# A change to a kernel

A Trainium2 kernel in raw Bass. Each change is traced through the code before it is run; then its result is given, and at the end why.

## The inputs

From the reference program:

~~~python
D_MODEL = 1024
BATCH = 1
SEQ = 256
DEPTH = 2
CHUNK = 64
GLA_HEADS = 4
GLA_DK = 64
GLA_DV = 128
GLA_RANK = 16
GLA_TAU = 16.0
RET_HEADS = 4
RET_DK = 128
RET_DV = 128
ROPE_BASE = 10000.0
D_FF = 2816
N_EXPERTS = 8
TOP_K = 2
D_FF_EXPERT = 1408
EPS = 1e-6
GLA_QK = GLA_HEADS * GLA_DK
GLA_V = GLA_HEADS * GLA_DV
RET_QK = RET_HEADS * RET_DK
RET_V = RET_HEADS * RET_DV
MIX_WIDTH = GLA_V + RET_V
IN_SPLITS = (GLA_QK, GLA_QK, GLA_V, GLA_V, GLA_RANK, RET_QK, RET_QK, RET_V, RET_V)
IN_WIDTH = sum(IN_SPLITS)
N_DENSE = (DEPTH + 1) // 2
N_MOE = DEPTH // 2
F32 = jnp.float32
CTX_LEN = 256
GRID_W = 64
MLA_HEADS = 8
QK_NOPE_DIM = 64
QK_ROPE_DIM = 32
QK_HEAD_DIM = QK_NOPE_DIM + QK_ROPE_DIM
V_HEAD_DIM = 64
Q_LORA_RANK = 256
KV_LORA_RANK = 128
MLA_OUT = MLA_HEADS * V_HEAD_DIM
CONV_DIM = 512
CONV_K = 3
D_IN = Q_LORA_RANK + KV_LORA_RANK + QK_ROPE_DIM + 3 * CONV_DIM
KV_COL_START = Q_LORA_RANK
KV_COL_END = Q_LORA_RANK + KV_LORA_RANK + QK_ROPE_DIM
N_MOD = 9
def setup_inputs(seed=0):
    out = dict(first_inputs(seed))
    for name, value in second_inputs(seed + 1).items():
        if name != "x":
            out[name + "_2"] = value
    return out
def setup_inputs(seed=0):
    import zlib
    import numpy as np
    out = dict(_drawn_inputs(seed))
    spreads = {}
    factors = {'norm_mix_g': 3.209,
     'norm_ffn_g': 2.944,
     'gla_b_alpha': 4.683,
     'gla_norm_g': 8.0,
     'ret_gn_g': 4.386,
     'ret_gn_b': 4.281,
     'ctx_2': 3.833,
     'b_ada_2': 3.21,
     'q_norm_w_2': 8.0,
     'kv_norm_w_2': 8.0}
    for name, (base, spread) in spreads.items():
        noise = np.random.default_rng([zlib.crc32(name.encode()), seed]).standard_normal(out[name].shape)
        drawn = base * np.exp(spread * noise) if base else spread * noise
        out[name] = __import__('jax').numpy.asarray(drawn.astype(out[name].dtype))
    for name, factor in factors.items():
        out[name] = (out[name] * factor).astype(out[name].dtype)
    return out
~~~

## The kernel

This version passes the check below. Parts that the changes do not touch are left out, as marked.

~~~python
import math
from contextlib import ExitStack
import numpy as np
import concourse.bass as bass
from concourse import mybir
F32 = mybir.dt.float32
F32R = mybir.dt.float32r
I32 = mybir.dt.int32
U32 = mybir.dt.uint32
ALU = mybir.AluOpType
ACT = mybir.ActivationFunctionType
AX = mybir.AxisListType
P = 128
D = 1024
KT = D // P
SEQ = 256
# ... lines 17 to 28 left out
D_FF = 2816
EXPERTS = 8
# ... lines 31 to 39 left out
ATTN_SCALE = 1.0 / math.sqrt(QK)
MOE = "ffn1.1"
MOE_BLOCKS = (2 * SEQ - EXPERTS) // P + EXPERTS
# ... lines 43 to 47 left out
MASK, GAP, BLOCKED, DIAGONAL, SLOTS, GATES = 1, 2, 3, 4, 5, 6
# ... lines 49 to 110 left out
def program(nc, a, out):
    ctx = ExitStack()
    with ctx:
# ... lines 114 to 117 left out
        def at(name, words, shape, dt=F32, where=None):
            if where is None:
                where = used[0]
                used[0] += -(-words // 8) * 8
                assert used[0] <= arena_words, (name, used[0], arena_words)
            return nc.alloc_sbuf_tensor_at(name, shape, dt, offset=arena_start + 4 * where), where
        X, _ = at("residual", 4096, [P, KT, 512])
        RING, ring_at = at("ring", 2048, [P, 4, 512])
        HN, hn_at = at("hn_split", 8192, [P, 8192], F32R)
        G, g_at = at("hidden_split", 2 * GT * 512, [P, 2 * GT * 512], F32R)
        RAW, _ = at("weights_raw", 3 * 2816, [P, 3, 2816])
        WS, ws_at = at("weights_split", 6 * FFN_GROUP, [P, 3, 2, FFN_GROUP], F32R)
        AH, ah_at = at("ada_halves", 3 * 1024, [P, 2, 4, 3 * P])
        AROW, _ = at("ada_rows", 384, [P, 3 * P])
        TAB, _ = at("tables", TABLE_W, [P, TABLE_W])
        MX, mx_at = at("mix_extra", 2048, [P, 2048])
        COLS, _ = at("vector_columns", PACKS * P, [P, PACKS * P])
        MOD1, _ = at("mod_first", 96, [P, 96])
        MOD2, _ = at("mod_second", 288, [P, 144, 2])
        COND1, _ = at("cond_first", 8, [P, KT])
        COND2, _ = at("cond_second", 16, [P, KT, 2])
        TRIG, trig_at = at("trig", 512, [P, 2, SEQ])
        CONDP1, _ = at("cond_first_padded", KT * 32, [P, KT, 32], F32, g_at + 2 * GT * 512 - 256)
        CONDP2, _ = at("cond_second_padded", KT * 32, [P, KT, 32], F32, trig_at)
        RS, _ = at("rstd", 512, [P, 512])
        AB, _ = at("norm_scale", 16, [P, KT, 2])
        HG, _ = at("half_gate", 16, [P, KT, 2])
        WAL, _ = at("w_alpha", 512, [16, DEPTH, 256])
        ROUT, _ = at("router_w", 64, [P, KT, EXPERTS])
        SMALL, _ = at("small", 96, [P, 96])
        IDX, _ = at("expert_index", 16, [P, 2, EXPERTS], U32)
        BLOCK_EXPERT, _ = at("block_expert", 16, [P, MOE_BLOCKS], I32)
        BLOCKS, _ = at("block_tables", 2 * MOE_BLOCKS, [P, 2 * MOE_BLOCKS])
        PACK, _ = at("vector_rows", 512, [P, PACKS, P], F32, mx_at)
        AF = [at(f"ada_first{i}", KT * D, [P, KT, D], F32, w)[0] for i, w in enumerate((hn_at, g_at))]
        TOKX, _ = at("token_rows", 2048, [P, 2, D], F32, g_at + KT * D)
        TOKC, _ = at("context_rows", 2048, [P, 2, D], F32, g_at + 4096)
        ROWF = [at(f"first_rows{i}", 512, [P, 512], F32, w)[0] for i, w in enumerate((trig_at, mx_at + 1280))]
        POSI, _ = at("positions", 256, [1, SEQ], I32, mx_at + 512)
        POSF, _ = at("positions_float", 256, [1, SEQ], F32, mx_at + 768)
        ANG, _ = at("angles", 768, [P, 3, SEQ], F32, mx_at + 1024)
        QT, _ = at("gla_q", 512, [P, 2, SEQ], F32, g_at)
        KG, _ = at("gla_k", 512, [P, 2, SEQ], F32, g_at + 512)
        VG, _ = at("gla_v", 1024, [P, 2, 512], F32, g_at + 1024)
        RG_G, _ = at("gla_gate", 1024, [P, 4, SEQ], F32, g_at + 2048)
        RQ, _ = at("ret_q", 1024, [P, 4, SEQ], F32, g_at + 3072)
        RK, _ = at("ret_k", 1024, [P, 4, SEQ], F32, g_at + 4096)
        RV, _ = at("ret_v", 1024, [P, 2, 512], F32, g_at + 5120)
        RG_R, _ = at("ret_gate", 1024, [P, 4, SEQ], F32, g_at + 6144)
        GA, _ = at("gla_rank", 256, [16, SEQ], F32, g_at + 7168)
        GD, _ = at("gla_decay", 3584, [P, 7, 512], F32, g_at + 7424)
        QF, _ = at("gla_products", 2048, [P, 4, 512], F32, hn_at + 2048)
        KD, _ = at("gla_key_decayed", 1024, [P, 2, 512], F32, hn_at + 6144)
        SG, _ = at("gla_state", 768, [P, 3, 2, P], F32, hn_at + 7168)
        SC, _ = at("gla_scores", 1024, [P, 8, P], F32, mx_at)
        KR, _ = at("ret_key_rows", 1024, [P, 2, 4, P], F32, mx_at + 1024)
        QD, _ = at("ret_q_decayed", 1024, [P, 4, SEQ], F32, g_at)
        SR, _ = at("ret_scores", 1024, [P, 2, 4, P], F32, g_at + 6144)
        OG, _ = at("gla_out", 1024, [P, 4, SEQ], F32, g_at + 8448)
        OR, _ = at("ret_out", 1024, [P, 4, SEQ], F32, g_at + 9472)
        SR2 = [at(f"ret_state{i}", 512, [P, 4, P], F32, g_at + w)[0] for i, w in enumerate((2048, 2560, 10496))]
        MIXG, _ = at("gla_split", 2048, [P, 2, 4, SEQ], F32R, g_at)
        MIXR, _ = at("ret_split", 2048, [P, 2, 4, SEQ], F32R, g_at + 3072)
        SQO, _ = at("out_squares", 1024, [P, 1024], F32, ring_at)
        RTO, _ = at("out_rstd", 1024, [P, 8, P], F32, ring_at + 1024)
        HROW, _ = at("token_rows_split", 4096, [P, 2, 2, D], F32R, hn_at)
        XB = [at(f"block_split{i}", 2048, [P, 2, KT, P], F32R, hn_at + 4096 + 2048 * i)[0] for i in range(2)]
        W2R, _ = at("expert_down", W2_PAIRS * 2 * D, [P, W2_PAIRS, 2, D], F32, g_at)
        HID, _ = at("block_hidden", FFN_GROUP, [P, FFN_GROUP], F32, g_at + W2_PAIRS * 2 * D)
        HIDT, _ = at("block_hidden_turned", FFN_GROUP, [P, GT, P], F32, g_at + W2_PAIRS * 2 * D + FFN_GROUP)
        RTAB, _ = at("route_tables", 2 * P, [P, 2 * P], F32, trig_at + 256)
        YS, _ = at("block_out_split", 2048, [P, 2, D], F32R, mx_at)
# ... lines 190 to 196 stand in the diff
        UP = [at(f"conv_in{i}", 516, [P, 2, 258], F32, ah_at + 1544 * i + 1024)[0] for i in range(2)]
        CQ, _ = at("latents", 1536, [P, 3, 512], F32, g_at + 6160)
        CNQ, _ = at("q_latent_split", 2048, [P, 2, 2, 512], F32R, ring_at)
        CNK, _ = at("kv_latent_split", 1024, [P, 2, 512], F32R, g_at + 10240)
        KPE, _ = at("rope_key", 512, [QK, 512], F32, mx_at)
        CY, _ = at("conv_out", 1024, [P, 2, 512], F32, mx_at + 512)
        CV = [CY[:, 0, :], CY[:, 1, :], GC[0][:, :], GC[1][:, :]]
        RS2, _ = at("rstd_kv", 512, [P, 512], F32, mx_at + 1536)
        QH, _ = at("mla_q", 4096, [QK, 8, 512], F32, g_at)
        KH, _ = at("mla_k", 4096, [QK, 8, 512], F32, g_at + 4096)
        VH, _ = at("mla_v", 2048, [P, 4, 512], F32, g_at + 8192)
        PR, _ = at("mla_probs", 2048, [P, 4, 512], F32, ring_at)
        PT = [at(f"mla_probs_t{i}", 1024, [P, 2, 4, P], F32, w)[0] for i, w in enumerate((mx_at + 512, g_at + 10240))]
        DG, _ = at("mla_sum_diagonals", 512, [P, 4, P], F32, mx_at)
        XT, _ = at("final_rows", 2048, [P, 2, D], F32, g_at)
        XF, _ = at("final_columns", 2048, [P, KT, SEQ], F32, g_at + 2048)
        PS = [ctx.enter_context(nc.psum_tensor(f"bank{i}", [P, 512], F32)) for i in range(8)]
# ... lines 214 to 233 left out
        x_updated = sem("x_updated")
# ... lines 235 to 275 left out
        S = stage
# ... lines 277 to 348 left out
        def ffn_weights(name):
            i = int(name[-1])
            if name == "ffn1.0":
                gate, upw, dn = a["ffn_w1"][0], a["ffn_w3"][0], a["ffn_w2"][0]
            else:
                x = "1" if name.startswith("ffna") else "2"
                both = a[f"w_ffn{x}_in_2"][i]
                gate, upw, dn = both[:, 0:D_FF], both[:, D_FF:2 * D_FF], a[f"w_ffn{x}_out_2"][i]
# ... lines 357 to 458 left out
        def square_tile(m, T):
            return RS[:, 0:T] if m == 0 else RING[:, 2 + m % 2, 512 - T:512]
# ... lines 461 to 467 stand in the diff
        def h_tile(k):
            return RING[:, k % 4, k // 4 * 256:k // 4 * 256 + 256]
        def up_raw(n):
            return RAW[:, (MOE_B + n // 2) % 3, n % 2 * FFN_GROUP:(n % 2 + 1) * FFN_GROUP]
        def up_split(n, part):
            return WS[:, (MOE_U + n) % 3, part, :]
# ... lines 474 to 477 left out
        def _(sp):
# ... lines 479 to 483 left out
            def load_block(n):
# ... lines 485 to 488 left out
                half = kts // 2
                if half:
                    sp.dma_start(dst[:, 0:half, :], src[:, 0:half, :]).then_inc(raw_full[n % 3], 16)
                    sp.dma_start(dst[:, half:, :], src[:, half:, :]).then_inc(raw_full[n % 3], 16)
# ... lines 493 to 498 left out
            def load_ffn(name):
                turns = FFN[name][0]
                u0, n0 = PH[name]
                gate, up, down = ffn_weights(name)
                with sp.Fori(0, turns) as g:
                    for p in range(15):
# ... lines 505 to 507 left out
                        if p < GT:
                            sp.dma_start(dst[:, 0:KT, 0:P], gate[g][:, :, p * P:(p + 1) * P]).then_inc(raw_full[s], 16)
# ... lines 510 to 514 left out
            def load_experts():
# ... lines 516 to 530 left out
                sp.wait_ge(S["moe_routed"], BLOCKED)
# ... lines 532 to 550 left out
                sp.wait_ge(split_both, MOE_U + UP_UNITS * MOE_BLOCKS)
# ... lines 552 to 578 left out
        def _(pe):
# ... lines 580 to 638 left out
            def norm(stage, T):
# ... lines 640 to 642 left out
                pick = lambda t: tab("tokpick")[:, 7 - t:7 - t + tiles]
# ... lines 644 to 655 left out
            def unit_pair(u, slot, banks, x_parts, wait_k):
# ... lines 657 to 669 left out
            def ffn(name):
# ... lines 671 to 677 left out
                with pe.Fori(0, turns) as g:
                    for p in range(30):
# ... lines 680 to 689 left out
                        else:
                            m = p - 2 * GT
                            pe.wait_ge(x_updated, g * (8 * seg) + (xu + seg * (m - 1)))
# ... lines 693 to 710 left out
            def experts():
                x, x0 = ADA[MOE], XU[MOE]
# ... lines 713 to 715 left out
                        pe.wait_ge(ada_copied, x.chunks + n)
                    ada_half_rows(7, CONDP2, h)
                def ada_turned(n):
# ... lines 719 to 738 stand in the diff
                            if b:
                                pe.wait_ge(S["moe_y_split"], 2 * b)
                            else:
                                pe.wait_ge(S["moe_routed"], SLOTS)
                        pe.wait_ge(split_both, MOE_U + n + 1)
                        for c, (c0, cn) in enumerate(UP_CHUNKS):
                            ps = PS[3 * w + c][:, 0:cn]
                            xh, xl = (XB[b % 2][:, part, k, :] for part in (0, 1))
                            wh, wl = (up_split(n, part)[:, c0:c0 + cn] for part in (0, 1))
                            mm(ps, xh, wh, start=k == 0, stop=False)
                            mm(ps, xl, wh, start=False, stop=False)
                            i = mm(ps, xh, wl, start=False, stop=k == KT - 1)
                            if c == 2:
                                i.then_inc(unit_done, 1)
                            elif v == UP_UNITS - 1:
# ... lines 754 to 761 stand in the diff
                            if v == 11:
                                ada_turned(b + 1)
                def turn(b):
                    for c, (c0, cn) in enumerate(UP_CHUNKS):
# ... lines 766 to 773 stand in the diff
                            i = pe.transpose(PS[7 if c == 1 else 6][:, f * P:(f + 1) * P], HID[:, c0 + f * P:c0 + (f + 1) * P],
                                             tab("ident"))
# ... lines 776 to 791 stand in the diff
                    for f in range(GT):
                        pe.wait_ge(S["moe_hidden_copied"], 3 * b + f // 4 + 1)
                        m = DOWN_PAIRS * b + f // 2
                        pe.wait_ge(wide_full[m % W2_PAIRS], 16 * (m // W2_PAIRS + 2))
                        for h in range(2):
                            i = mm(PS[4 + h][:, :], HIDT[:, f, :], W2R[:, m % W2_PAIRS, f % 2, h * 512:(h + 1) * 512],
                                   start=f == 0, stop=f == GT - 1)
                            if h:
# ... lines 800 to 814 stand in the diff
                    for t in range(2):
                        h = h_tile(k)[:, t * P:(t + 1) * P]
# ... lines 817 to 827 left out
                pe.wait_ge(S["moe_routed"], MASK)
                mm(PS[5][:, 0:8], tab("ones"), mask(0), start=True, stop=False)
                mm(PS[5][:, 0:8], tab("ones"), mask(1), start=False, stop=True)
                mm(PS[5][:, 8:16], BEFORE, mask(0), start=True, stop=True)
                mm(PS[5][:, 16:24], tab("ones"), mask(0), start=True, stop=False)
# ... lines 833 to 847 stand in the diff
                part = lambda k, p: (MIXG, MIXR)[k // 4][:, p, k % 4, :]
                def products(m, k):
                    w = [split_view((u0 + m) % 3, p, KT, P)[:, k, :] for p in (0, 1)]
                    i = passes(PS[m % 2][:, 0:SEQ], w, [part(k, p) for p in (0, 1)], k == order[0], k == order[-1])
# ... lines 852 to 858 left out
                for m in range(2, KT):
                    pe.wait_ge(x_updated, XU[name] + m - 1)
# ... lines 861 to 863 left out
            def out_phase(name, T):
                u0, _ = PH[name]
                seg = T // 256
                for m in range(KT):
                    pe.wait_ge(x_updated, XU[name] + seg * (m - 1))
# ... lines 869 to 1183 left out
        def _(act):
# ... lines 1185 to 1189 left out
            def split(u, slot, raw, full, used):
# ... lines 1191 to 1195 left out
                act.activation(split_view(slot, 0, kts, n), raw, ACT.Copy).then_inc(split_high, 1)
# ... lines 1197 to 1204 left out
            def ahead_loop(g, name, p):
                u0, n0 = PH[name]
                b, half = p // 2, p % 2
# ... lines 1208 to 1212 left out
            def square(m, T, updated, seg=slice(None)):
                act.wait_ge(x_updated, updated)
# ... lines 1215 to 1227 left out
            def norm_high(T, scale, shift):
                for k in range(KT):
                    scaled_[0] += 1
                    act.wait_ge(scaled, scaled_[0])
                    for h in range(T // 256):
# ... lines 1233 to 1235 left out
                        x = act.activation(RING[:, k % 4, c], RING[:, k % 4, c], ACT.Identity, bias=shift(k, h),
                                           scale=scale(k, h))
# ... lines 1238 to 1244 left out
            def ffn(name):
# ... lines 1246 to 1252 left out
                with act.Fori(0, turns) as g:
                    for p in range(30):
# ... lines 1255 to 1266 left out
                        elif p < 2 * GT:
                            act.wait_ge(drained[1], g * GT + (dr[1] + f + 1))
                            act.activation(gs(0, T)[:, f, :], RING[:, 1, 0:T], ACT.Copy).then_inc(g_high, 1)
# ... lines 1270 to 1278 left out
            def ada_parts(g, x, p):
# ... lines 1280 to 1284 left out
                for c in range(x.per):
                    if p == x.use_at[2 * c + 1] + 1:
                        act.wait_ge(ada_used, x.halves(g, c, 1) + 2)
                        act.wait_ge(ada_done, x.done(g, c - 1))
                        act.activation(AROW[:, :], PS[7 - c % 2][:, 0:ADA_COLS], ACT.Copy).then_inc(ada_copied, 1)
            def experts():
                x, x0 = ADA[MOE], XU[MOE]
# ... lines 1292 to 1295 left out
                def copy_ada(n):
                    act.wait_ge(ada_used, x.halves(n, 0, 1) + 2)
                    act.wait_ge(ada_done, x.done(n, -1))
                    act.activation(AROW[:, :], PS[7][:, 0:ADA_COLS], ACT.Copy).then_inc(ada_copied, 1)
                    if n + 1 < x.n_turns:
                        load_ada(n + 1)
                def split_up(n):
                    block = MOE_B + n // 2
# ... lines 1304 to 1314 stand in the diff
                for k in range(KT):
                    scaled_[0] += 1
                    act.wait_ge(scaled, scaled_[0])
                    act.activation(h_tile(k), h_tile(k), ACT.Identity, bias=mod1(1, 3, k), scale=ab(k, 0))\
                        .then_inc(S["route_h"], 1)
                for half in range(2):
                    act.wait_ge(S["h_turned"], half + 1)
                    for t in range(2):
                        act.activation(HROW[:, 0, t, 512 * half:512 * half + 512], PS[2 * t + half][:, :], ACT.Copy)\
                            .then_inc(S["h_row_high"], 1)
                copy_ada(0)
# ... lines 1326 to 1334 stand in the diff
                            copy_ada(b + 1)
                        split_up(UP_UNITS * b + v)
# ... lines 1337 to 1339 left out
                    for c, (c0, cn) in enumerate(UP_CHUNKS):
                        act.wait_ge(S["moe_hidden_turned"], 3 * b + c + 1)
                        act.activation(HIDT[:, 4 * c:4 * c + cn // P, :].rearrange("p a b -> p (a b)"),
# ... lines 1343 to 1361 stand in the diff
                    square(m, SEQ, x0 + KT * (MOE_BLOCKS - 1) + m + 1)
                table(ACT.Sqrt)
                last_square(MOE, x0 + KT * MOE_BLOCKS)
# ... lines 1365 to 1379 left out
            for layer in range(DEPTH):
# ... lines 1381 to 1389 left out
                if layer == 0:
                    for n in range(4):
# ... lines 1392 to 1394 left out
                        act.activation(ROWF[n % 2][:, :], PS[(7, 0)[n % 2]][:, :], ACT.Copy).then_inc(first_copied, 1)
# ... lines 1396 to 1407 left out
                def decay_exp():
                    act.wait_ge(S["decay_made"], layer + 1)
                    for dst, src, s in ((0, 3, 1.0), (1, 3, -1.0), (2, 5, 1.0)):
                        act.activation(GD[:, dst, :], GD[:, src, :], ACT.Exp, scale=s / TAU).then_inc(S["decay_exp"], 1)
                def gla_keys():
                    act.wait_ge(S["gla_keys_turned"], layer + 1)
                    act.activation(KD[:, 1, :], PS[7][:, :], ACT.Copy).then_inc(S["gla_keys_copied"], 1)
                def ret_keys():
                    act.wait_ge(S["ret_keys_turned"], layer + 1)
                    for t in range(2):
                        for h in range(HEADS):
                            act.activation(KR[:, t, h, :], PS[5 + t][:, h * P:(h + 1) * P], ACT.Copy,
                                           scale=tab("ret_key")[:, h:h + 1]).then_inc(S["ret_keys_copied"], 1)
# ... lines 1421 to 1439 left out
                def roots(ready, place, at_col, signal):
                    act.wait_ge(*ready)
                    act.activation(SMALL[:, at_col:at_col + 8], PS[4][:, place:place + 8], ACT.Sqrt, bias=tab("eps"),
                                   scale=1.0 / P).then_inc(signal, 1)
                def ret_split():
                    act.wait_ge(S["ret_weighted"], 4 * (layer + 1))
                    act.activation(MIXR[:, 0, :, :], OR[:, :, :], ACT.Copy).then_inc(S["ret_high"], 1)
# ... lines 1447 to 1454 left out
                for i in range(29):
                    ahead(u0 + i, 10 ** 9)
                    if layer == 0 and 5 <= i <= 12:
                        k = i - 5
                        act.wait_ge(x_updated, 8)
# ... lines 1460 to 1464 left out
                    if layer == 0 and 0 <= c < IN_CHUNKS:
# ... lines 1466 to 1468 left out
                        if h == 1:
                            act.wait_ge(ada_done, 4 + c)
                            act.activation(AROW[:, :], PS[4][:, 0:ADA_COLS], ACT.Copy).then_inc(ada_copied, 1)
# ... lines 1472 to 1486 left out
                for h in range(HEADS):
                    act.wait_ge(S["gla_weighted"], 4 * layer + h + 1)
                    act.activation(MIXG[:, 0, h, :], OG[:, h, :], ACT.Copy).then_inc(S["gla_high"], 1)
# ... lines 1490 to 1502 left out
            for layer in range(DEPTH):
# ... lines 1504 to 1513 left out
                def conv_gate(u, i, j, dst):
# ... lines 1515 to 1517 left out
                    act.activation(dst[j % 2][:, 0:Tq], PS[i % 2][:, 0:Tq], ACT.Copy).then_inc(drained[i % 2], 1)
                for i in range(10):
                    ahead(u0 + i, 10 ** 9)
                    if i < 3:
                        act.wait_ge(unit_done, u0 + i + 1)
                        Tu = Tq if i < 2 else T
                        act.activation(CQ[:, i, 0:Tu], PS[i % 2][:, 0:Tu], ACT.Copy).then_inc(drained[i % 2], 1)
# ... lines 1525 to 1536 left out
                    if i == 8:
                        for j, Tu in ((0, Tq), (1, Tq), (2, T)):
                            act.wait_ge(S["latent_scaled"], 3 * layer + j + 1)
                            dst = CNQ[:, 0, j, 0:Tu] if j < 2 else CNK[:, 0, :]
                            act.activation(dst, CQ[:, j, 0:Tu], ACT.Copy).then_inc(S["latent_high"], 1)
# ... lines 1542 to 1548 left out
                for i in range(2):
                    ahead(u0 + i, 10 ** 9)
                    act.wait_ge(unit_done, u0 + i + 1)
                    for h in range(4):
                        act.activation(KH[0:NOPE, 4 * i + h, :], PS[h][0:NOPE, :], ACT.Copy).then_inc(drained[h], 1)
# ... lines 1554 to 1561 left out
                def conv_split(j):
                    act.wait_ge(S["conv_made"], 4 * layer + j + 1)
                    act.activation(hn(0, Tq)[:, 4 + j, :], CV[j][:, 0:Tq], ACT.Copy).then_inc(S["conv_high"], 1)
# ... lines 1565 to 1569 left out
                for n in range(len(pairs) + 2):
                    if n < len(pairs):
                        w = 512 - pairs[n][2] * P
                        for i in (2 * n, 2 * n + 1):
# ... lines 1574 to 1579 left out
                            act.activation(PR[:, q, 0:w], PS[ATT_BANKS[q]][:, 0:w], ACT.Exp, bias=SMALL[:, 4 + q:5 + q],
                                           scale=ATTN_SCALE, accum_out=SMALL[:, 8 + q:9 + q]).then_inc(S["att_exp"], 1)
                    if n in (1, 2):
                        conv_split(n + 1)
                    if 1 <= n <= len(pairs):
                        w = 512 - pairs[n - 1][2] * P
                        for i in (2 * n - 2, 2 * n - 1):
# ... lines 1587 to 1589 left out
                            act.activation(PT[n % 2 ^ 1][:, i % 2, 0:w // P, :].rearrange("p a b -> p (a b)"),
                                           PS[5 + i % 2][:, 0:w], ACT.Copy).then_inc(S["att_copied"], 1)
                    if n >= 2 and (n - 1) % per == 0:
                        j = (n - 1) // per - 1
                        act.wait_ge(S["att_done"], done + n - 1)
                        act.activation(hn(0, Tq)[:, j, :], PS[j % 2][:, 0:Tq], ACT.Copy).then_inc(S["att_high"], 1)
# ... lines 1596 to 1600 left out
            for k in range(KT):
                act.wait_ge(turned, KT + k + 1)
                act.activation(XT[:, :, k * P:(k + 1) * P], PS[2 + k % 2][:, 0:SEQ].rearrange("p (t n) -> p t n", t=2),
                               ACT.Copy).then_inc(turned_out, 1)
# ... lines 1605 to 1608 left out
        def _(dve):
            tt, ts, stt = dve.tensor_tensor, dve.tensor_scalar, dve.scalar_tensor_tensor
# ... lines 1611 to 1626 left out
            def ahead_loop(g, name, p):
                u0, n0 = PH[name]
                b, half = p // 2, p % 2
# ... lines 1630 to 1633 left out
            def add_square(m, T, ready, added):
# ... lines 1635 to 1637 left out
                tt(RS[:, 0:T], RS[:, 0:T], square_tile(m, T), ALU.add).then_inc(square_added, 1)
            def norm_rstd(T):
# ... lines 1640 to 1643 left out
                tt(RS[:, 0:T].rearrange("p (t c) -> p t c", t=n), tab("ident").unsqueeze(1).broadcast_to([P, n, P]),
                   SMALL[:, RSTD][:, 0:n].unsqueeze(2).broadcast_to([P, n, P]), ALU.mult).then_inc(diagonal_ready, 1)
# ... lines 1646 to 1659 left out
            def norm_final(dst, gain, signal, stage=None):
                dve.wait_ge(rstd_spread, norms[0])
                for k in range(KT + 1):
                    if k < KT:
                        stt(dst[:, k, 0:SEQ], X[:, k, 0:SEQ], gain(k), PS[5][:, 0:SEQ], ALU.mult, ALU.mult).then_inc(signal, 1)
# ... lines 1665 to 1667 left out
            def residual(m, s, ps, gate, prev=None):
                if prev is not None:
                    dve.wait_ge(x_updated, prev)
                c = slice(s * 256, s * 256 + 256)
                stt(X[:, m, c], ps, gate, X[:, m, c], ALU.mult, ALU.add).then_inc(x_updated, 1)
            def ffn(name, gate):
# ... lines 1674 to 1676 left out
                dr, gh, x0 = DR[name], GH_AT[name], XU[name]
# ... lines 1678 to 1680 left out
                with dve.Fori(0, turns) as g:
                    for p in range(30):
# ... lines 1683 to 1700 left out
                        if p >= 2 * GT:
# ... lines 1702 to 1706 left out
                            for s in range(seg):
                                residual(m, s, src[:, s * 256:s * 256 + 256], gate(m, s),
                                         g * (8 * seg) + (x0 + m * seg + s - KT * seg + 1))
                        if n_ada and p == 29:
                            x = ADA[name]
                            dve.wait_ge(ada_done, x.done(g, x.per - 1))
                            if name == "ffn1.0":
                                tt(MOD1[:, bass.ds(g * 24 + 48, 24)], PS[4][:, 0:24],
                                   COLS[:, bass.ds(g * 24 + (COL["ada_b"] + 48), 24)], ALU.add).then_inc(mod_ready, 1)
                            else:
                                bias = COLS[:, bass.ds(g * n_ada + (COL["b_ada_2"] + x.first), n_ada)]
                                tt(MOD2[:, bass.ds(g * n_ada + x.first, n_ada), :],
                                   PS[4][:, 0:2 * n_ada].rearrange("p (a b) -> p a b", b=2),
                                   bias.unsqueeze(2).broadcast_to([P, n_ada, 2]), ALU.add).then_inc(mod_ready, 1)
# ... lines 1721 to 1724 left out
                dve.wait_ge(x_updated, x0 + turns * KT * seg)
            def experts(gate):
                x, x0 = ADA[MOE], XU[MOE]
# ... lines 1728 to 1732 left out
                def row_low(half):
                    for t in range(2):
                        dve.wait_ge(S["h_row_high"], 2 * half + t + 1)
# ... lines 1736 to 1750 stand in the diff
                        dve.wait_ge(S["moe_placed"], b)
                    link(ts(FIRST[:, :], SLOT_ROWS[:, 0, :], row, None, ALU.is_equal))
                    stt(PLACE[b % 2][:, :], SLOT_ROWS[:, 1, :], row, FIRST[:, :], ALU.is_equal, ALU.add).then_inc(S["moe_placed"], 1)
# ... lines 1754 to 1764 stand in the diff
                    tt(MOD2[:, ADA_TILES * n:ADA_TILES * (n + 1), :], PS[6][:, 0:2 * ADA_TILES].rearrange("p (a b) -> p a b", b=2),
                       spread(bias, ADA_TILES, 2), ALU.add).then_inc(mod_ready, 1)
                pad_cond(CONDP2, COND2[:, :, :], 2)
# ... lines 1768 to 1778 left out
                for c in range(2):
                    link(tt(choice[:, 2 * c:2 * c + 2, :], repeat(tab("iota"), 2, EXPERTS),
                            index[:, :, c:c + 1].broadcast_to([P, 2, EXPERTS]), ALU.is_equal))
                tt(r(80, 8, 2), choice[:, 0:2, :], choice[:, 2:4, :], ALU.add).then_inc(S["moe_routed"], 1)
                tt(r(280, 2), top[:, :, 1], top[:, :, 0], ALU.subtract).then_inc(S["moe_routed"], 1)
# ... lines 1784 to 1786 left out
                link(stt(blocks_of, PS[5][:, 0:8], P + 0.5, blocks_of, ALU.is_gt, ALU.add))
                link(dve.tensor_tensor_scan(upto, tab("ones")[:, 0:8], blocks_of, 0.0, ALU.mult, ALU.add))
                link(ts(r(96, 8), upto, float(P), None, ALU.mult))
                link(tt(r(128, EXPERTS, MOE_BLOCKS), spread(BLOCK_AT, MOE_BLOCKS, EXPERTS),
                        repeat(r(96, 8), MOE_BLOCKS, EXPERTS), ALU.is_ge))
                link(dve.reduce_sum(r(216, MOE_BLOCKS), r(128, EXPERTS, MOE_BLOCKS), AX.X))
                ts(BLOCK_EXPERT[:, :], r(216, MOE_BLOCKS), EXPERTS - 1.0, None, ALU.min).then_inc(S["moe_routed"], 1)
                link(tt(before, upto, blocks_of, ALU.subtract))
                link(stt(slot_of, repeat(before, 2, EXPERTS), float(P), PS[5][:, 8:24].rearrange("p (t n) -> p t n", t=2),
                         ALU.mult, ALU.add))
                for c in range(2):
# ... lines 1798 to 1809 stand in the diff
                dve.tensor_copy(SLOT_ROWS[:, :, :].rearrange("p a b -> p (a b)"), PS[4][:, :]).then_inc(S["moe_routed"], 1)
                split_up(1)
                split_up(2)
                dve.wait_ge(S["router_exp"], 1)
                link(ts(r(284, 2), r(282, 2), 1.0, None, ALU.add))
                link(dve.reciprocal(r(288, 2), r(284, 2)))
                link(tt(r(290, 2), r(282, 2), r(288, 2), ALU.mult))
                inside = r(300, MOE_BLOCKS, 4)
                link(ts(inside, SLOT_IN, -0.5, None, ALU.is_gt))
                link(stt(inside, SLOT_IN, P - 0.5, inside, ALU.is_lt, ALU.mult))
                link(tt(inside, inside, spread(r(288, 4), 4, MOE_BLOCKS), ALU.mult))
                tt(GATE_IN, inside[:, 0:2, :], inside[:, 2:4, :], ALU.add).then_inc(S["moe_routed"], 1)
                dve.wait_ge(S["moe_routed"], GATES)
                for b in range(MOE_BLOCKS):
# ... lines 1824 to 1826 left out
                        add_modulation(b + 1)
                    for c, (c0, cn) in enumerate(UP_CHUNKS):
# ... lines 1829 to 1852 stand in the diff
                b = MOE_BLOCKS - 1
                for k in range(KT):
                    if k >= 2:
                        add_square(k - 1, SEQ, SQ[MOE][0] + k, SQ[MOE][1] + k - 2)
                    dve.wait_ge(S["moe_scattered"], 4 * b + k // 2 + 1)
                    residual(k, 0, PS[(2, 3, 0, 1)[k // 2]][:, k % 2 * SEQ:(k % 2 + 1) * SEQ], gate(k), x0 + KT * (b - 1) + k + 1)
                dve.wait_ge(x_updated, x0 + KT * MOE_BLOCKS)
            def out_phase(name, T, gate):
                u0, u1 = PH[name][0], ends[name][0]
                seg = T // 256
                for u in range(u0, u1):
# ... lines 1864 to 1868 left out
                    for s in range(seg):
                        residual(m, s, PS[(0 if name[:4] == "out1" else 2) + m % 2][:, s * 256:s * 256 + 256], gate(m, s))
                dve.wait_ge(x_updated, XU[name] + KT * seg)
# ... lines 1872 to 1878 left out
            def token_columns(banks, at_token, done):
                for b in range(4):
                    dve.wait_ge(turned, done + b + 1)
                    dve.tensor_copy(X[:, 2 * b:2 * b + 2, at_token:at_token + SEQ],
                                    PS[banks[b]][:, :].rearrange("p (k t) -> p k t", k=2)).then_inc(x_updated, 1)
# ... lines 1884 to 1893 left out
            tt(MOD1[:, 0:16], PS[4][:, ADA_COLS:ADA_COLS + 16], col("ada_b", 0, 16), ALU.add).then_inc(mod_ready, 1)
# ... lines 1895 to 1913 left out
            for layer in range(DEPTH):
# ... lines 1915 to 1928 left out
                def gate_abs():
# ... lines 1930 to 1935 left out
                    stt(GD[:, 5, :], GD[:, 4, :], -1.0, GD[:, 4, :], ALU.mult, ALU.max).then_inc(S["gate_abs"], 1)
                def decay():
# ... lines 1938 to 1942 left out
                    tt(GD[:, 5, :].rearrange("p (c t) -> p c t", t=CHUNK), b[:, :, CHUNK - 1:CHUNK].broadcast_to([P, 8, CHUNK]),
                       b, ALU.subtract).then_inc(S["decay_made"], 1)
                def gla_products():
# ... lines 1946 to 1950 left out
                    stt(QF[:, 0, :], q, s, GD[:, 0, :], ALU.mult, ALU.mult).then_inc(S["gla_products"], 1)
                    tt(QF[:, 1, :], k, GD[:, 1, :], ALU.mult).then_inc(S["gla_products"], 1)
                    stt(QF[:, 2, :], q, s, GD[:, 1, :], ALU.mult, ALU.mult).then_inc(S["gla_products"], 1)
# ... lines 1954 to 2031 left out
                def ret_centre():
                    dve.wait_ge(S["ret_means"], layer + 1)
                    for j in range(2):
                        o = OR[:, 2 * j:2 * j + 2, :].rearrange("p a b -> p (a b)")
                        stt(o, PS[5 + j][:, :], -1.0 / P, o, ALU.mult, ALU.add).then_inc(S["ret_centred"], 1)
# ... lines 2037 to 2258 left out
def kernel(**inputs):
# ... lines 2260 to 2265 left out
    pick = np.zeros((EXPERTS, EXPERTS, P), np.float32)
    pick[np.arange(EXPERTS), np.arange(EXPERTS)] = 1.0
# ... lines 2268 to 2274 left out
~~~

## The check

Each version is built for the chip and then run in the instruction-level simulator with its race detector on. The run must end, and the outputs must be finite and agree with the reference within bounds. A version can fail by a data race, a semaphore race, a deadlock, NaN or inf, wrong values, a read of memory that it has not written, or a refusal by the build. The simulator fills memory that was never written with NaN and refuses most reads of bytes that still belong to an earlier tile.

## Change 1, to the kernel above

~~~diff
--- before.py
+++ after.py
@@ -190,7 +190,7 @@
         ROUTE, _ = at("routing", 512, [P, 512], F32, mx_at)
         SLOT_ROWS, _ = at("slot_rows", 512, [P, 2, SEQ], F32, ring_at)
         PLACE = [at(f"block_place{i}", 256, [P, SEQ], F32R, ring_at + 512 + 256 * i)[0] for i in range(2)]
-        PICK = [at(f"block_pick{i}", 256, [P, 2, P], F32R, ring_at + 1024 + 256 * i)[0] for i in range(2)]
+        PICK, _ = at("block_pick", 512, [P, 2, 2 * P], F32R, ring_at + 1024)
         FIRST, _ = at("first_choice_place", 256, [P, SEQ], F32, ring_at + 1536)
         GB = [at(f"conv_gate_b{i}", 512, [P, 512], F32, ah_at + 1544 * i)[0] for i in range(2)]
         GC = [at(f"conv_gate_c{i}", 512, [P, 512], F32, ah_at + 1544 * i + 512)[0] for i in range(2)]
@@ -461,7 +461,7 @@
         ROOT, RSTD, DUMMY = slice(80, 84), slice(84, 88), slice(88, 89)
         SLOT_IN = SMALL[:, 0:4 * MOE_BLOCKS].rearrange("p (c b) -> p c b", c=4)
         GATE_IN = SMALL[:, 4 * MOE_BLOCKS:6 * MOE_BLOCKS].rearrange("p (t b) -> p t b", t=2)
-        SLOT_GATE = SMALL[:, 6 * MOE_BLOCKS:6 * MOE_BLOCKS + 2]
+        SLOT_GATE = SMALL[:, 6 * MOE_BLOCKS:6 * MOE_BLOCKS + 4]
         BEFORE, SLOT_NUMBER = RTAB[:, 0:P], RTAB[:, P:2 * P]
         BLOCK_AT, BLOCK_ROW = BLOCKS[:, 0:MOE_BLOCKS], BLOCKS[:, MOE_BLOCKS:2 * MOE_BLOCKS]
         MOE_U, MOE_B = PH[MOE]
@@ -719,20 +719,26 @@
                     pe.wait_ge(ada_copied, x.chunks + n + 1)
                     pe.wait_ge(mod_ready, x.mods + n)
                     ada_columns(0, AROW, ADA_TILES, 2, 6)
-                def gather(b):
-                    pe.wait_ge(S["moe_picked"], 2 * (b + 1))
-                    for half in range(2):
-                        for k in range(4 * half, 4 * half + 4):
-                            for n in range(4):
-                                t, part = n // 2, n % 2
-                                i = mm(PS[half][:, k % 4 * P:(k % 4 + 1) * P], HROW[:, part, t, k * P:(k + 1) * P],
-                                       PICK[b % 2][:, t, :], start=n == 0, stop=n == 3)
-                        i.then_inc(S["moe_gathered"], 1)
+                def gather(b, n):
+                    pe.wait_ge(S["moe_picked"], b + n)
+                    for k in range(KT):
+                        for i in range(4):
+                            t, part = i // 2, i % 2
+                            x = mm(PS[k // 2 if n == 2 else k // 4][:, k % (4 // n) * n * P:(k % (4 // n) + 1) * n * P],
+                                   HROW[:, part, t, k * P:(k + 1) * P], PICK[:, t, 0:n * P], start=i == 0, stop=i == 3)
+                        if k % 4 == 3:
+                            x.then_inc(S["moe_gathered"], 1)
+                def slot_gates(b, n):
+                    for i in range(n):
+                        for t in range(2):
+                            x = mm(PS[7][:, i:i + 1], PICK[:, t, i * P:(i + 1) * P].bitcast(F32), GATE_IN[:, t, b + i:b + i + 1],
+                                   start=t == 0, stop=t == 1)
+                    x.then_inc(S["moe_gate_sum"], 1)
                 def up(b):
                     for v in range(UP_UNITS):
                         n, k, w = UP_UNITS * b + v, v // 2, v % 2
                         if v == 0:
-                            pe.wait_ge(S["moe_x_split"], 2 * (b + 1))
+                            pe.wait_ge(S["moe_x_split"], 2 + (b + 1) // 2 * 4)
                             if b > 1:
                                 pe.wait_ge(x_updated, x0 + KT * (b - 1))
                         if v == 1:
@@ -754,8 +760,7 @@
                                 i.then_inc(S["moe_up_part"], 1)
                         if b + 1 < x.n_turns:
                             if v == 1:
-                                if b:
-                                    pe.wait_ge(S["moe_gate_copied"], b)
+                                pe.wait_ge(S["moe_gate_copied"], (b + 1) // 2 + 1)
                                 ada_rows(b + 1, 0)
                             if v == 6:
                                 ada_rows(b + 1, 1)
@@ -766,8 +771,8 @@
                         pe.wait_ge(S["moe_hidden"], 3 * b + c + 1)
                         if c == 0 and b < x.n_turns:
                             pe.wait_ge(mod_ready, x.mods + min(b + 2, x.n_turns))
-                        if c == 1 and b:
-                            pe.wait_ge(S["moe_gate_copied"], b)
+                        if c == 1:
+                            pe.wait_ge(S["moe_gate_copied"], (b + 1) // 2 + 1)
                         if c == 2:
                             pe.wait_ge(S["moe_hidden_copied"], 3 * b + 1)
                         for f in range(cn // P):
@@ -776,16 +781,14 @@
                         i.then_inc(S["moe_hidden_turned"], 1)
                         if c == 0 and b:
                             pe.wait_ge(S["moe_silu"], 3 * b + 3)
-                            scatter(b - 1, (2, 3, 2, 3))
-                def scatter(b, banks):
+                            scatter(b - 1)
+                def scatter(b):
                     pe.wait_ge(S["moe_y_split"], 2 * (b + 1))
                     pe.wait_ge(S["moe_placed"], b + 1)
                     for q in range(4):
-                        if q >= 2 and banks[q] == banks[q - 2]:
-                            pe.wait_ge(x_updated, x0 + KT * b + 2 * (q - 1))
                         for k in (2 * q, 2 * q + 1):
                             for part in range(2):
-                                i = mm(PS[banks[q]][:, k % 2 * SEQ:(k % 2 + 1) * SEQ], YS[:, part, k * P:(k + 1) * P],
+                                i = mm(PS[(2, 3, 0, 1)[q]][:, k % 2 * SEQ:(k % 2 + 1) * SEQ], YS[:, part, k * P:(k + 1) * P],
                                        PLACE[b % 2][:, :], start=part == 0, stop=part == 1)
                         i.then_inc(S["moe_scattered"], 1)
                 def down(b):
@@ -800,15 +803,11 @@
                                 i.then_inc(S["moe_down"], 1)
                             elif f == GT - 1:
                                 i.then_inc(S["moe_y_part"], 1)
-                        if f == 4:
-                            if b == 0:
-                                pe.wait_ge(S["moe_routed"], GATES)
-                            for t in range(2):
-                                i = mm(PS[7][:, 0:1], PICK[b % 2][:, t, :].bitcast(F32), GATE_IN[:, t, b:b + 1],
-                                       start=t == 0, stop=t == 1)
-                            i.then_inc(S["moe_gate_sum"], 1)
-                        if f == 5 and b + 1 < MOE_BLOCKS:
-                            gather(b + 1)
+                        if f == 5 and b % 2 == 0 and b + 1 < MOE_BLOCKS:
+                            if b:
+                                pe.wait_ge(x_updated, x0 + KT * b)
+                            gather(b + 1, 2)
+                            slot_gates(b + 1, 2)
                 pe.wait_ge(small_loaded, 32)
                 for k in range(KT):
                     pe.wait_ge(S["route_h"], k + 1)
@@ -833,15 +832,17 @@
                 mm(PS[5][:, 16:24], BEFORE, mask(1), start=False, stop=True).then_inc(S["moe_products"], 1)
                 ada_turned(0)
                 pe.wait_ge(S["h_row_split"], 4)
-                gather(0)
+                gather(0, 1)
                 pe.wait_ge(S["moe_routed"], DIAGONAL)
                 mm(PS[4][:, 0:SEQ], tab("ones"), RS[:, 0:SEQ], start=True, stop=True)
                 mm(PS[4][:, SEQ:512], tab("ones"), FIRST[:, :], start=True, stop=True).then_inc(S["moe_products"], 1)
+                pe.wait_ge(S["moe_routed"], GATES)
+                slot_gates(0, 1)
                 for b in range(MOE_BLOCKS):
                     up(b)
                     turn(b)
                     down(b)
-                scatter(MOE_BLOCKS - 1, (2, 3, 0, 1))
+                scatter(MOE_BLOCKS - 1)
             def out1(name, layer):
                 u0, _ = PH[name]
                 order = (4, 5, 6, 7, 0, 1, 2, 3)
@@ -1304,11 +1305,19 @@
                     act.wait_ge(raw_full[block % 3], 32 * (block // 3 + 1))
                     act.wait_ge(unit_done, MOE_U + n - 2)
                     act.activation(up_split(n, 0), up_raw(n), ACT.Copy).then_inc(split_high, 1)
-                def block_high(b):
+                def block_high(b, n):
                     for half in range(2):
-                        act.wait_ge(S["moe_gathered"], 2 * b + half + 1)
-                        act.activation(XB[b % 2][:, 0, 4 * half:4 * half + 4, :].rearrange("p a b -> p (a b)"),
-                                       PS[half][:, :], ACT.Copy).then_inc(S["moe_x_high"], 1)
+                        act.wait_ge(S["moe_gathered"], (b + n) // 2 * 2 + half + 1)
+                        for bank in ((half,) if n == 1 else (2 * half, 2 * half + 1)):
+                            for i in range(n):
+                                act.activation(XB[(b + i) % 2][:, 0, 4 // n * bank:4 // n * (bank + 1), :],
+                                               PS[bank][:, :].rearrange("p (k i s) -> p k i s", i=n, s=P)[:, :, i, :], ACT.Copy)\
+                                    .then_inc(S["moe_x_high"], 1)
+                def slot_gates(b, n):
+                    act.wait_ge(S["moe_gate_sum"], (b + n) // 2 + 1)
+                    for i in range(n):
+                        x = act.activation(SLOT_GATE[:, (b + i) % 4:(b + i) % 4 + 1], PS[7][:, i:i + 1], ACT.Copy)
+                    x.then_inc(S["moe_gate_copied"], 1)
                 act.dma_start(RTAB[:, :], a["tables"][:, TABLE_W:TABLE_W + ROUTE_W]).then_inc(route_loaded, 16)
                 act.dma_start(BLOCKS[:, :], a["tables"][:, TABLE_W + ROUTE_W:]).then_inc(route_loaded, 16)
                 load_ada(0)
@@ -1326,9 +1335,10 @@
                 act.wait_ge(S["moe_routed"], GAP)
                 act.activation(ROUTE[:, 282:284], ROUTE[:, 280:282], ACT.Exp).then_inc(S["router_exp"], 1)
                 table(ACT.Silu)
-                block_high(0)
+                block_high(0, 1)
                 for n in range(3):
                     split_up(n)
+                slot_gates(0, 1)
                 for b in range(MOE_BLOCKS):
                     for v in range(3, UP_UNITS):
                         if v == 11 and b + 1 < x.n_turns:
@@ -1343,19 +1353,19 @@
                                        PS[7 if c == 1 else 6][:, 0:cn], ACT.Copy).then_inc(S["moe_hidden_copied"], 1)
                     if b + 1 < MOE_BLOCKS:
                         split_up(UP_UNITS * (b + 1))
-                    act.wait_ge(S["moe_gate_sum"], b + 1)
-                    act.activation(SLOT_GATE[:, b % 2:b % 2 + 1], PS[7][:, 0:1], ACT.Copy).then_inc(S["moe_gate_copied"], 1)
                     if b + 1 < MOE_BLOCKS:
-                        block_high(b + 1)
+                        if b % 2 == 0:
+                            block_high(b + 1, 2)
+                            slot_gates(b + 1, 2)
                         split_up(UP_UNITS * (b + 1) + 1)
                         split_up(UP_UNITS * (b + 1) + 2)
-                    act.wait_ge(S["moe_gate_copied"], b + 1)
+                    act.wait_ge(S["moe_gate_copied"], (b + 1) // 2 + 1)
                     if b:
                         act.wait_ge(S["moe_scattered"], 4 * b)
                     for h in range(2):
                         act.wait_ge(*((S["moe_down"], GT * (b + 1)) if h else (S["moe_y_part"], b + 1)))
                         act.activation(YS[:, 0, h * 512:(h + 1) * 512], PS[4 + h][:, :], ACT.Copy,
-                                       scale=SLOT_GATE[:, b % 2:b % 2 + 1]).then_inc(S["moe_y_high"], 1)
+                                       scale=SLOT_GATE[:, b % 4:b % 4 + 1]).then_inc(S["moe_y_high"], 1)
                 u0 = next_split[0] = PH["ffna.0"][0]
                 ahead(u0 - 1, u0 + 2)
                 for m in range(7):
@@ -1736,15 +1746,14 @@
                         c = slice(512 * half, 512 * half + 512)
                         tt(HROW[:, 1, t, c], PS[2 * t + half][:, :], HROW[:, 0, t, c].bitcast(F32), ALU.subtract)\
                             .then_inc(S["h_row_split"], 1)
-                def pick(b):
-                    if b >= 2:
-                        dve.wait_ge(S["moe_gathered"], 2 * (b - 1))
-                        dve.wait_ge(S["moe_gate_sum"], b - 1)
+                def pick(b, i, n):
+                    if b:
+                        dve.wait_ge(S["moe_gate_sum"], (b - i + n) // 2)
                     for t in range(2):
-                        p = PICK[b % 2][:, t, :]
+                        p = PICK[:, t, i * P:(i + 1) * P]
                         link(ts(p, SLOT_NUMBER, SLOT_IN[:, t, b:b + 1], None, ALU.is_equal))
-                        stt(p, SLOT_NUMBER, SLOT_IN[:, 2 + t, b:b + 1], p.bitcast(F32), ALU.is_equal, ALU.add)\
-                            .then_inc(S["moe_picked"], 1)
+                        x = stt(p, SLOT_NUMBER, SLOT_IN[:, 2 + t, b:b + 1], p.bitcast(F32), ALU.is_equal, ALU.add)
+                    x.then_inc(S["moe_picked"], 1)
                 def place(b):
                     row = BLOCK_ROW[:, b:b + 1]
                     if b:
@@ -1754,11 +1763,16 @@
                 def split_up(n):
                     dve.wait_ge(split_high, MOE_U + n + 1)
                     tt(up_split(n, 1), up_raw(n), up_split(n, 0).bitcast(F32), ALU.subtract).then_inc(split_both, 1)
-                def block_low(b):
-                    for half in range(2):
-                        dve.wait_ge(S["moe_x_high"], 2 * b + half + 1)
-                        xh, xl = (XB[b % 2][:, part, 4 * half:4 * half + 4, :].rearrange("p a b -> p (a b)") for part in (0, 1))
-                        tt(xl, PS[half][:, :], xh.bitcast(F32), ALU.subtract).then_inc(S["moe_x_split"], 1)
+                def block_low(b, n):
+                    highs_ = 0 if b == 0 else 2 + 8 * ((b - 1) // 2)
+                    for bank in range(2 * n):
+                        highs_ += n
+                        dve.wait_ge(S["moe_x_high"], highs_)
+                        for i in range(n):
+                            xh, xl = (XB[(b + i) % 2][:, part, 4 // n * bank:4 // n * (bank + 1), :] for part in (0, 1))
+                            x = tt(xl, PS[bank][:, :].rearrange("p (k i s) -> p k i s", i=n, s=P)[:, :, i, :], xh.bitcast(F32),
+                                   ALU.subtract)
+                        x.then_inc(S["moe_x_split"], 1)
                 def add_modulation(n):
                     dve.wait_ge(ada_done, x.done(n, 0))
                     bias = COLS[:, COL["b_ada_2"] + ADA_TILES * n:COL["b_ada_2"] + ADA_TILES * (n + 1)]
@@ -1798,12 +1812,12 @@
                     link(tt(r(248, 8, 4)[:, 2 * c:2 * c + 2, :], choice[:, 2 * c:2 * c + 2, :], slot_of, ALU.mult))
                 link(dve.reduce_sum(r(228, 4), r(248, 8, 4), AX.X))
                 link(tt(SLOT_IN, spread(r(228, 4), 4, MOE_BLOCKS), repeat(BLOCK_AT, 4, MOE_BLOCKS), ALU.subtract))
-                pick(0)
+                pick(0, 0, 1)
                 row_low(1)
                 for c, dst in ((0, RS[:, 0:SEQ]), (1, FIRST[:, :])):
                     i = tt(dst.rearrange("p (a b) -> p a b", a=2), repeat(tab("ident"), 2, P), spread(r(228 + 2 * c, 2), 2, P), ALU.mult)
                 i.then_inc(S["moe_routed"], 1)
-                block_low(0)
+                block_low(0, 1)
                 add_modulation(0)
                 split_up(0)
                 dve.wait_ge(S["moe_products"], SPREAD)
@@ -1829,24 +1843,26 @@
                         dve.wait_ge(S["moe_silu"], 3 * b + c + 1)
                         dve.wait_ge(*((S["moe_up_part"], 2 * b + c + 1) if c < 2 else (unit_done, MOE_U + UP_UNITS * (b + 1))))
                         tt(HID[:, c0:c0 + cn], HID[:, c0:c0 + cn], PS[3 + c][:, 0:cn], ALU.mult).then_inc(S["moe_hidden"], 1)
-                    if b + 1 < MOE_BLOCKS:
-                        pick(b + 1)
+                    if b + 1 < MOE_BLOCKS and b % 2 == 0:
+                        pick(b + 1, 0, 2)
+                        pick(b + 2, 1, 2)
                     if b:
                         for k in range(KT):
                             dve.wait_ge(S["moe_scattered"], 4 * (b - 1) + k // 2 + 1)
-                            residual(k, 0, PS[2 + k // 2 % 2][:, k % 2 * SEQ:(k % 2 + 1) * SEQ], gate(k),
+                            residual(k, 0, PS[(2, 3, 0, 1)[k // 2]][:, k % 2 * SEQ:(k % 2 + 1) * SEQ], gate(k),
                                      x0 + KT * (b - 2) + k + 1 if b > 1 else None)
                     if b + 1 < MOE_BLOCKS:
                         split_up(UP_UNITS * (b + 1))
-                        block_low(b + 1)
+                        if b % 2 == 0:
+                            block_low(b + 1, 2)
                         split_up(UP_UNITS * (b + 1) + 1)
                         split_up(UP_UNITS * (b + 1) + 2)
                     place(b)
-                    dve.wait_ge(S["moe_gate_copied"], b + 1)
+                    dve.wait_ge(S["moe_gate_copied"], (b + 1) // 2 + 1)
                     for h in range(2):
                         dve.wait_ge(S["moe_y_high"], 2 * b + h + 1)
                         c = slice(h * 512, (h + 1) * 512)
-                        stt(YS[:, 1, c], PS[4 + h][:, :], SLOT_GATE[:, b % 2:b % 2 + 1], YS[:, 0, c].bitcast(F32),
+                        stt(YS[:, 1, c], PS[4 + h][:, :], SLOT_GATE[:, b % 4:b % 4 + 1], YS[:, 0, c].bitcast(F32),
                             ALU.mult, ALU.subtract).then_inc(S["moe_y_split"], 1)
                 u0 = next_split[0] = PH["ffna.0"][0]
                 ahead(u0 - 1, u0 + 2)
~~~

### Trace

1. The diff, hunk by hunk.
- `PICK` becomes one tensor [P, 2, 256] F32R at ring words 1024..1535. It replaces two [P, 2, 128] buffers.
- `SLOT_GATE` widens to SMALL columns 66..69.
- PE: `gather(b, n)`, a new `slot_gates(b, n)` on PS[7], and new counts in `up` for `moe_x_split` and `moe_gate_copied`.
- PE `turn`: the wait for c == 1. `scatter` always uses banks 2, 3, 0, 1 and loses its inner `x_updated` wait.
- PE `down`: gather, into banks 0..3, and gates only for even b. The prologue gains a GATES wait and `slot_gates(0, 1)`.
- ACT: `block_high(b, n)`, `slot_gates`, `SLOT_GATE` index b % 4.
- DVE: `pick(b, i, n)`, `block_low(b, n)`, residual banks, gate waits.

2. Sizes. MOE_BLOCKS = 504 // 128 + 8 = 11. Groups are block 0, then (1,2), (3,4), (5,6), (7,8), (9,10). Even b from 0 to 8 starts the pair b+1, b+2, and b = 10 starts none. `pick(b + 2)` therefore peaks at 10, inside `SLOT_IN`. `SLOT_GATE` ends at column 70, below ROOT at 80; printed MoE code uses 0..65 for the tables. No arena growth, since `PICK` is placed at `ring_at + 1024`, and 2*256 words equals the old pair of buffers.

3. Does the new PICK layout hit live ring bytes? `pick(0, 0, 1)` writes words 1024..1151 and 1280..1407. The second range is `h_tile(6)`, where the old code touched only `h_tile(2)` first. The last readers of `h_tile(6)` are the PE router and transpose matmuls, issued before the PE mask products in PS[5]. DVE consumes PS[5][:, 8:24] for `slot_of` before `pick(0)`. The TensorE page of the Trainium skill says matmuls complete in program order, so those reads are over. FIRST starts at 1536 and PLACE ends at 1023. At the end, ACT `square` writes RING[:, 2, 256:512], words 1280..1535, for even m > 0. The last PICK readers are `gather(9, 2)` and `slot_gates(9, 2)` in down(8), and ACT waited for `moe_gate_sum` 6 long before. Closed.

4. Picked counts. Each `pick` increments once. `gather(0,1)` waits 1, `gather(1,2)` waits 3, `gather(5,2)` waits 7, `gather(9,2)` waits 11. All match. Only the t = 1 `stt` increments; is t = 0 covered? The Trainium skill's PSUM page calls the VectorE queue strict FIFO, so the later completion covers the earlier write, and the `link(ts` between them also waits. Closed.

5. PICK is now single-buffered: can a pick overwrite bits still read? `pick(1,0,2)` waits `moe_gate_sum` 3//2 = 1, and `pick(2,1,2)` waits 1. `pick(3,0,2)` waits 2, `pick(9,0,2)` 5, `pick(10,1,2)` 5. Gate sums run: (0) 1, (1,2) 2, (3,4) 3, (5,6) 4, (7,8) 5, (9,10) 6. `slot_gates` follows `gather` on PE, so its completion covers the gather reads too. Closed by the `(b - i + n) // 2` wait.

6. Gather layout. n = 1: bank k//4, column k%4*128. n = 2: bank k//2, column k%2*256, width 256. Each is inside one bank, and each group opens and closes before the next. For n = 2, `k % 4 == 3` increments at banks 0,1 complete and at banks 2,3 complete. ACT waits `(b + n) // 2 * 2 + half + 1`: 1,2 for block 0; 3,4 for (1,2); 11,12 for (9,10). ACT reads `(k i s)` with i = n, destination k range 2*bank..2*bank+1, which matches. `moe_x_high` gains 2, then 8 per pair. `block_low` starts at 0, 2, 10, ... and adds 2 per bank. `moe_x_split` gains 2, then 4 per pair. `up` waits 2, 6, 6, 10, 10, ..., 22, all reachable and sufficient. ACT reads both i halves before DVE touches that bank, so no ACT/DVE bank conflict.

7. XB reuse. During down(b), b even, both XB[1] and XB[0] are rewritten. XB[0] was read by up(b), XB[1] by up(b-1). Both precede gather(b+1) on PE, and ACT writes only after `moe_gathered`. Block b+2 data then sits in XB[0] until up(b+2), and nothing writes it at b+1. Closed.

8. Banks 0..3 for gather in down(b). Gate banks 0..2 were read by silu and bank 3 by the DVE multiply; `turn` waits `moe_hidden` up to 3b+3. The scatter(b-1) data in banks 2,3,0,1 is read by `residual`. PE waits `x_updated` x0 + 8b, the count after block b-1's eighth tile (x0 + 8(b-1) + 8). For b = 0 no scatter exists. For odd b, up(b+1) waits x0 + 8b before v = 0. Closed.

9. Scatter without the inner wait. In turn(b), c == 0, `moe_silu` 3b+3 frees banks 0,1,2 and `moe_hidden` 3b+1 frees bank 3. DVE reads banks 4,5 for the remaining multiplies, and PE writes none of those. Each DVE residual waits `moe_scattered` for its own q. The final scatter(10) writes the same four banks used by scatter(9). Its wait `moe_y_split` 22 follows the iteration 10 residuals on the in-order DVE queue. Closed.

10. PS[7]. Prologue `slot_gates(0,1)` follows `ada_turned(0)`, which waited for the ACT copy, and the GATES wait, so GATE_IN exists. In down(b) at f = 5, the wait `3*b + f//4 + 1` = 3b+2 means turn chunk 1 was copied out of PS[7]. Afterwards, `ada_rows` at v = 1 and turn c = 1 wait `moe_gate_copied` (b+1)//2+1: b=0 1, b=1 2, b=2 2, b=3 3, b=8 5, b=9 6, b=10 6. The copies total 6. The ada accumulation from v = 1 to v = 6 is not crossed by a gate group, so no start flag clears its bits. The two gate columns are computed one after the other, so the second start cannot harm the first sum. Closed.

11. SLOT_GATE reuse. Pair (3,4) writes slots 3 and 0 during iteration 2; slot 0 was read for block 0 by ACT and by DVE `stt`. ACT's write follows PE gather(3), which follows scatter(0) and its `moe_y_split` wait. Pair (5,6) writes slots 1,2 in iteration 4; block 2's reads precede scatter(2) in turn(3). Readers wait `moe_gate_copied` on both engines. Closed.

12. Could the order deadlock? Prologue: DVE needs ACT `split_up` 0..2 before GATES; ACT does those before its `slot_gates(0,1)`. ACT `split_up(2)` needs `unit_done` MOE_U, which the previous phase supplies, not up(0). PE reaches gather(0,1) and SPREAD before waiting for GATES. Loop, b = 2: DVE picks 3,4 (gate sum 2, from down(0)), then residuals (PE scatter(1) in turn(2)), then `split_up(48)` (ACT issued it before `block_high`), then `block_low(3,2)`. PE gather(3) needs only picks and residuals. ACT `block_high` then `slot_gates` follow PE's order. Iteration 1 skips all this on all three engines. Iteration 10 likewise. No cycle.

13. Names and operands. `x` inside `gather`, `slot_gates`, `pick`, `block_low` is local to each nested function, so ADA's `x` stays intact. DVE `tt` in `block_low` takes one PSUM input and one SBUF input. Matmul sides are F32R/F32R in gather and F32/F32 through `.bitcast(F32)` in the gates. Outputs to PSUM are fp32. Closed.

14. Weighing. Every changed count matches for block 0, middle pairs and the last pair. The riskiest new access is gather(b+1, 2) writing banks 0..3 while the residual of block b-1 may read them; `pe.wait_ge(x_updated, x0 + KT * b)` closes it. The remaining risk lies in lines left out, such as other use of SMALL 68..69. The forecast is a pass.

Verdict before the run: it passes the check (chance of passing: 90 in 100).

### Result

The version passed the check. It also gave the right result on a Trainium2 chip.

## Why change 1 passed

A near version failed with a data race:

~~~text
PsumBankConflict: PSUM bank conflict (core 0): DVE READ(bank0) and the earlier Activation READ(bank0) both use PSUM bank 0, partitions 0-31, and nothing orders them: the earlier instruction is Activation instruction #515 and engine DVE is only synchronized with Activation instructions through #514.
Prior Instruction I-17061 : ACT Activation out=[dt.float32r@block_split0_113_set:[[2048, 128], [1, 256]]] in=[dt.float32@bank0_set+128:[[512, 128], [256, 2], [1, 128]], 0, 1, 0] func=ActivationFunctionType.Copy  update:S[moe_x_high]++1
[cut]
~~~

From that version to this one:

~~~diff
--- before.py
+++ after.py
@@ -1767,7 +1767,7 @@
                     highs_ = 0 if b == 0 else 2 + 8 * ((b - 1) // 2)
                     for bank in range(2 * n):
+                        highs_ += n
+                        dve.wait_ge(S["moe_x_high"], highs_)
                         for i in range(n):
-                            highs_ += 1
-                            dve.wait_ge(S["moe_x_high"], highs_)
                             xh, xl = (XB[(b + i) % 2][:, part, 4 // n * bank:4 // n * (bank + 1), :] for part in (0, 1))
                             x = tt(xl, PS[bank][:, :].rearrange("p (k i s) -> p k i s", i=n, s=P)[:, :, i, :], xh.bitcast(F32),
~~~

With `n == 2` one PSUM bank holds columns of two blocks. `block_high` therefore issues two ACT copies per bank, and `block_low` two DVE subtractions on the same bank. DVE may start only when both copies are done. The line that ensures it is `highs_ += n` with one `dve.wait_ge(S["moe_x_high"], highs_)` placed before `for i in range(n)`. For pair (1,2) the waits are 4, 6, 8 and 10, each the count after a bank's second copy.

The near version added 1 inside the `i` loop. Its first wait for that pair was 3, so DVE could read bank 0 for `i = 0` while ACT still read it for `i = 1`. The message shows this: the ACT source is `bank0_set+128`, the second block's columns, its output is `block_split0`, and DVE is synchronized only through ACT #514 while the conflict is with #515.

The rule comes from the message and from the PSUM page of the Trainium skill: two engines on one bank and quadrant collide, read against read included, whatever columns they touch. Data dependence alone did hold in the near version. Its behaviour on a chip was not run; by that page it would raise `PSUM_COLLISION` if the accesses overlapped.

For b > 0, the gather's write of banks 0 to 3 in `down(b)` is held behind the residual reads by `pe.wait_ge(x_updated, x0 + KT * b)`.

The trace in hindsight. The forecast was right. Step 6 decided it: "ACT reads both i halves before DVE touches that bank", exactly what the near version lacked. Step 14 ranked the residual banks as riskiest instead.

Step 6 is false in "adds 2 per bank" for the start at 0: block 0 has n = 1 and adds 1. Step 12 is false in "Iteration 1 skips all this": iteration 1 still runs the residuals of block 0 and `split_up(32)`; it skips the picks, gather, `block_high` and `block_low`. "Iteration 10 likewise" is false in the same way: iteration 10 still runs the residuals of block 9.

Step 4 rests on VectorE's in-order queue for the t = 0 write that no longer increments, and names `link`, whose body is left out, only as a second ground; the pass agrees for the simulator, and the chip run gave the right result.

To carry over. When one PSUM bank starts to serve several reads by one engine before another engine reads it, check that the second engine waits for the count after the last read of that bank, not just for the read that produced its own operand.
